# Float32r relative-bias rows and regrouped attention logits matmuls over two auxiliary PSUM banks

A Trainium2 kernel in Tile, reviewed for correctness before it was run.

## The reference

~~~python
import math
import jax, jax.numpy as jnp
from jax import lax
import numpy as np
D_MODEL = 2048
BATCH = 1
SEQ = 256
DEPTH = 2
N_A_LAYERS = (DEPTH + 1) // 2
N_B_LAYERS = DEPTH - N_A_LAYERS
RET_HEADS = 8
RET_DK = D_MODEL // RET_HEADS
RET_DV = 2 * RET_DK
RET_VDIM = RET_HEADS * RET_DV
RET_CHUNK = 128
ROPE_BASE = 10000.0
GN_EPS = 1e-5
ATT_HEADS = 16
ATT_DH = D_MODEL // ATT_HEADS
MOBA_BLOCK = 256
MOBA_TOPK = 3
MOBA_QCHUNK = 16
REL_BUCKETS = 32
REL_MAX_DIST = 1024
D_FF = 4 * D_MODEL
PLE_DIM = 256
RMS_EPS = 1e-6
NEG_INF = -1e30
kernel_name = "yoco_retention_moba_hybrid"
def rms_norm(x, g):
    xf = x.astype(jnp.float32)
    y = xf * lax.rsqrt(jnp.mean(xf * xf, axis=-1, keepdims=True) + RMS_EPS)
    return (y * g.astype(jnp.float32)).astype(x.dtype)
def rotary(x, pos):
    half = x.shape[-1] // 2
    inv = ROPE_BASE ** (-jnp.arange(half, dtype=jnp.float32) / half)
    ang = pos.astype(jnp.float32)[:, None] * inv[None, :]
    cos = jnp.cos(ang)[None, :, None, :]
    sin = jnp.sin(ang)[None, :, None, :]
    x1, x2 = x[..., :half], x[..., half:]
    return jnp.concatenate([x1 * cos - x2 * sin, x1 * sin + x2 * cos], axis=-1)
def retention(xn, w_in, w_out):
    B, S, _ = xn.shape
    C = RET_CHUNK
    nC = S // C
    proj = xn @ w_in
    q, k, v, g = jnp.split(proj, [D_MODEL, 2 * D_MODEL, 2 * D_MODEL + RET_VDIM], axis=-1)
    pos = jnp.arange(S)
    q = rotary(q.reshape(B, S, RET_HEADS, RET_DK).astype(jnp.float32), pos)
    k = rotary(k.reshape(B, S, RET_HEADS, RET_DK).astype(jnp.float32), pos) * (RET_DK ** -0.5)
    v = v.reshape(B, S, RET_HEADS, RET_DV).astype(jnp.float32)
    log_gamma = jnp.log1p(-jnp.exp2(-5.0 - jnp.arange(RET_HEADS, dtype=jnp.float32)))
    idx = jnp.arange(C)
    diff = idx[:, None] - idx[None, :]
    decay_mat = jnp.where(diff[None] >= 0,
                          jnp.exp(jnp.maximum(diff, 0)[None].astype(jnp.float32) * log_gamma[:, None, None]),
                          0.0)
    zeta = jnp.exp((C - 1 - idx)[None].astype(jnp.float32) * log_gamma[:, None])
    xi = jnp.exp((idx + 1)[None].astype(jnp.float32) * log_gamma[:, None])
    chunk_decay = jnp.exp(C * log_gamma)
    def to_chunks(t):
        return t.reshape(B, nC, C, t.shape[2], t.shape[3]).transpose(1, 0, 3, 2, 4)
    qc, kc, vc = to_chunks(q), to_chunks(k), to_chunks(v)
    scores = jnp.einsum('nbhqd,nbhkd->nbhqk', qc, kc) * decay_mat[None, None]
    intra = jnp.einsum('nbhqk,nbhke->nbhqe', scores, vc)
    def step(state, inp):
        qn, kn, vn = inp
        out = jnp.einsum('bhqd,bhde->bhqe', qn, state) * xi[None, :, :, None]
        state = state * chunk_decay[None, :, None, None] + \
            jnp.einsum('bhkd,bhke->bhde', kn * zeta[None, :, :, None], vn)
        return state, out
    state0 = jnp.zeros((B, RET_HEADS, RET_DK, RET_DV), jnp.float32)
    _, inter = lax.scan(step, state0, (qc, kc, vc))
    y = (intra + inter).transpose(1, 0, 3, 2, 4).reshape(B, S, RET_HEADS, RET_DV)
    mu = jnp.mean(y, axis=-1, keepdims=True)
    var = jnp.mean(jnp.square(y - mu), axis=-1, keepdims=True)
    y = ((y - mu) * lax.rsqrt(var + GN_EPS)).reshape(B, S, RET_VDIM)
    out = jax.nn.silu(g.astype(jnp.float32)) * y
    return out.astype(xn.dtype) @ w_out
def t5_bucket(dist):
    n = jnp.maximum(dist, 0)
    max_exact = REL_BUCKETS // 2
    nf = jnp.maximum(n, max_exact).astype(jnp.float32)
    large = max_exact + (jnp.log(nf / max_exact) / math.log(REL_MAX_DIST / max_exact)
                         * (REL_BUCKETS - max_exact)).astype(jnp.int32)
    large = jnp.minimum(large, REL_BUCKETS - 1)
    return jnp.where(n < max_exact, n, large)
def shared_kv(h, g_kv, w_kv):
    B, S, _ = h.shape
    nblk = -(-S // MOBA_BLOCK)
    s_pad = nblk * MOBA_BLOCK
    kv = rms_norm(h, g_kv) @ w_kv
    k, v = jnp.split(kv, 2, axis=-1)
    def blocks(t):
        t = t.reshape(B, S, ATT_HEADS, ATT_DH).transpose(0, 2, 1, 3)
        t = jnp.pad(t, ((0, 0), (0, 0), (0, s_pad - S), (0, 0)))
        return t.reshape(B, ATT_HEADS, nblk, MOBA_BLOCK, ATT_DH)
    k_blocks, v_blocks = blocks(k), blocks(v)
    k_means = jnp.mean(k_blocks.astype(jnp.float32), axis=3)
    return k_blocks, v_blocks, k_means
def moba_attention(xn, w_q, w_o, k_blocks, v_blocks, k_means, rel_bias):
    B, S, _ = xn.shape
    H, dh, BLK, QC = ATT_HEADS, ATT_DH, MOBA_BLOCK, MOBA_QCHUNK
    nblk = k_blocks.shape[2]
    s_pad = nblk * BLK
    nqc = s_pad // QC
    topk = min(MOBA_TOPK, nblk)
    scale = dh ** -0.5
    q = (xn @ w_q).reshape(B, S, H, dh).transpose(0, 2, 1, 3)
    q = jnp.pad(q, ((0, 0), (0, 0), (0, s_pad - S), (0, 0)))
    q_blk = jnp.arange(s_pad) // BLK
    gate = jnp.einsum('bhsd,bhnd->bhsn', q, k_means, preferred_element_type=jnp.float32)
    past = jnp.arange(nblk)[None, :] < q_blk[:, None]
    gate = jnp.where(past[None, None], gate, NEG_INF)
    _, sel = lax.top_k(gate, topk)
    valid = sel < q_blk[None, None, :, None]
    def by_chunk(t):
        t = t.reshape((B, H, nqc, QC) + t.shape[3:])
        t = jnp.moveaxis(t, 2, 1)
        return t.reshape((B * nqc, H, QC) + t.shape[4:])
    qx, selx, validx = by_chunk(q), by_chunk(sel), by_chunk(valid)
    bidx = jnp.repeat(jnp.arange(B, dtype=jnp.int32), nqc)
    cidx = jnp.tile(jnp.arange(nqc, dtype=jnp.int32), B)
    h_ar = jnp.arange(H)
    bias_t = rel_bias.T
    def chunk_attn(args):
        qc, sc, vc, b, c = args
        qpos = c * QC + jnp.arange(QC)
        blk = (c * QC) // BLK
        k_own = lax.dynamic_slice(k_blocks, (b, 0, blk, 0, 0), (1, H, 1, BLK, dh)).reshape(H, BLK, dh)
        v_own = lax.dynamic_slice(v_blocks, (b, 0, blk, 0, 0), (1, H, 1, BLK, dh)).reshape(H, BLK, dh)
        k_sel = k_blocks[b, h_ar[:, None, None], sc]
        v_sel = v_blocks[b, h_ar[:, None, None], sc]
        dist_own = qpos[:, None] - (blk * BLK + jnp.arange(BLK))[None, :]
        l_own = jnp.einsum('hqd,hkd->hqk', qc, k_own, preferred_element_type=jnp.float32) * scale
        l_own = jnp.where(dist_own[None] >= 0, l_own + bias_t[:, t5_bucket(dist_own)], NEG_INF)
        dist_sel = qpos[None, :, None, None] - (sc[..., None] * BLK + jnp.arange(BLK))
        l_sel = jnp.einsum('hqd,hqjkd->hqjk', qc, k_sel, preferred_element_type=jnp.float32) * scale
        l_sel = l_sel + bias_t[h_ar[:, None, None, None], t5_bucket(dist_sel)]
        l_sel = jnp.where(vc[..., None], l_sel, NEG_INF)
        logits = jnp.concatenate([l_own, l_sel.reshape(H, QC, topk * BLK)], axis=-1)
        probs = jax.nn.softmax(logits, axis=-1).astype(v_own.dtype)
        p_own = probs[..., :BLK]
        p_sel = probs[..., BLK:].reshape(H, QC, topk, BLK)
        return jnp.einsum('hqk,hkd->hqd', p_own, v_own) + \
            jnp.einsum('hqjk,hqjkd->hqd', p_sel, v_sel)
    out = lax.map(chunk_attn, (qx, selx, validx, bidx, cidx))
    out = out.reshape(B, nqc, H, QC, dh).transpose(0, 1, 3, 2, 4).reshape(B, s_pad, H * dh)
    return out[:, :S] @ w_o
def sq_relu_mlp(xn, w_up, w_down):
    return jnp.square(jax.nn.relu(xn @ w_up)) @ w_down
def per_layer_embed(h, p_i, g, w_up, w_gate):
    gate = jax.nn.sigmoid(rms_norm(h, g) @ w_gate)
    return (p_i @ w_up) * gate
def setup_inputs(seed: int = 0) -> dict:
    key = jax.random.key(seed)
    ks = jax.random.split(key, 20)
    f32 = jnp.float32
    def normal(k, shape, fan_in):
        return jax.random.normal(k, shape, f32) * (fan_in ** -0.5)
    def gain(k, shape):
        return 1.0 + 0.02 * jax.random.normal(k, shape, f32)
    ret_cols = 2 * D_MODEL + 2 * RET_VDIM
    return {
        "x": jax.random.normal(ks[0], (BATCH, SEQ, D_MODEL), f32),
        "p": jax.random.normal(ks[1], (DEPTH, BATCH, SEQ, PLE_DIM), f32),
        "ret_norm_g": gain(ks[2], (N_A_LAYERS, D_MODEL)),
        "ret_w_in": normal(ks[3], (N_A_LAYERS, D_MODEL, ret_cols), D_MODEL),
        "ret_w_out": normal(ks[4], (N_A_LAYERS, RET_VDIM, D_MODEL), RET_VDIM),
        "kv_norm_g": gain(ks[5], (D_MODEL,)),
        "w_kv": normal(ks[6], (D_MODEL, 2 * D_MODEL), D_MODEL),
        "att_norm_g": gain(ks[7], (N_B_LAYERS, D_MODEL)),
        "att_w_q": normal(ks[8], (N_B_LAYERS, D_MODEL, D_MODEL), D_MODEL),
        "att_w_o": normal(ks[9], (N_B_LAYERS, D_MODEL, D_MODEL), D_MODEL),
        "rel_bias": 0.5 * jax.random.normal(ks[10], (REL_BUCKETS, ATT_HEADS), f32),
        "mlp_norm_g": gain(ks[11], (DEPTH, D_MODEL)),
        "mlp_w_up": normal(ks[12], (DEPTH, D_MODEL, D_FF), D_MODEL),
        "mlp_w_down": normal(ks[13], (DEPTH, D_FF, D_MODEL), D_FF),
        "ple_norm_g": gain(ks[14], (DEPTH, D_MODEL)),
        "ple_w_up": normal(ks[15], (DEPTH, PLE_DIM, D_MODEL), PLE_DIM),
        "ple_w_gate": normal(ks[16], (DEPTH, D_MODEL, D_MODEL), D_MODEL),
        "final_norm_g": gain(ks[17], (D_MODEL,)),
    }
def reference(x, p, ret_norm_g, ret_w_in, ret_w_out, kv_norm_g, w_kv, att_norm_g, att_w_q,
              att_w_o, rel_bias, mlp_norm_g, mlp_w_up, mlp_w_down, ple_norm_g, ple_w_up,
              ple_w_gate, final_norm_g):
    h = x
    k_blocks = v_blocks = k_means = None
    for i in range(DEPTH):
        if i < N_A_LAYERS:
            h = h + retention(rms_norm(h, ret_norm_g[i]), ret_w_in[i], ret_w_out[i])
        else:
            j = i - N_A_LAYERS
            h = h + moba_attention(rms_norm(h, att_norm_g[j]), att_w_q[j], att_w_o[j],
                                   k_blocks, v_blocks, k_means, rel_bias)
        h = h + sq_relu_mlp(rms_norm(h, mlp_norm_g[i]), mlp_w_up[i], mlp_w_down[i])
        h = h + per_layer_embed(h, p[i], ple_norm_g[i], ple_w_up[i], ple_w_gate[i])
        if i == N_A_LAYERS - 1:
            k_blocks, v_blocks, k_means = shared_kv(h, kv_norm_g, w_kv)
    return rms_norm(h, final_norm_g)
_drawn_inputs = setup_inputs
def setup_inputs(seed=0):
    import zlib
    import numpy as np
    out = dict(_drawn_inputs(seed))
    spreads = {}
    factors = {'kv_norm_g': 8.0,
     'att_norm_g': 8.0,
     'mlp_norm_g': 2.77,
     'ple_norm_g': 42.32,
     'final_norm_g': 8.08}
    for name, (base, spread) in spreads.items():
        noise = np.random.default_rng([zlib.crc32(name.encode()), seed]).standard_normal(out[name].shape)
        drawn = base * np.exp(spread * noise) if base else spread * noise
        out[name] = __import__('jax').numpy.asarray(drawn.astype(out[name].dtype))
    for name, factor in factors.items():
        out[name] = (out[name] * factor).astype(out[name].dtype)
    return out
~~~

## The kernel before

This version passed the check below.

~~~python
import math
import numpy as np
import concourse.bacc as bacc
import concourse.bass as bass
import concourse.tile as tile
from concourse import mybir
from concourse.bass_utils import run_bass_kernel_spmd
F32 = mybir.dt.float32
F32R = mybir.dt.float32r
I32 = mybir.dt.int32
AF = mybir.ActivationFunctionType
ALU = mybir.AluOpType
AX = mybir.AxisListType
P = 128
S = 256
D = 2048
KD = D // P
DEPTH = 2
RH, RDK, RDV = 8, 256, 512
RV = RH * RDV
AH, DH = 16, 128
GH = 4
FF = 4 * D
FH = FF // 2
PD = 256
RMS_EPS = 1e-6
GN_EPS = 1e-5
NEG = -1e30
UC = 1024
LEAD = 4
LOOK = 3
WARM = 8
BR = 32
G_RET, G_MLP0, G_PLE0, G_KV, G_ATT, G_MLP1, G_PLE1, G_FIN = range(8)
def order_a(tiles, per, lead):
    out = [(n, u) for u in range(per) for n in range(lead)]
    return out + [(n, u) for n in range(lead, tiles) for u in range(per)]
def pack(units):
    u = units.reshape(-1, 2, P, UC).transpose(0, 2, 1, 3)
    return u
def cut_a(w, lead):
    k, n = w.shape
    per, tiles = k // UC, n // P
    u = w.reshape(per, 8, P, tiles, P).transpose(3, 0, 2, 1, 4)
    u = u.reshape(tiles, per, P, UC)
    return np.stack([u[a, b] for a, b in order_a(tiles, per, lead)])
def cut_b(w):
    k, n = w.shape
    u = w.reshape(k // 256, 2, P, n // 512, 512).transpose(3, 0, 2, 1, 4)
    return u.reshape(-1, P, UC)
def cut_d(w):
    u = w.reshape(4, 4, P, 2, 2, P).transpose(0, 3, 2, 4, 1, 5)
    return u.reshape(-1, P, UC)
class Core:
    def __init__(self, nc, tc, pools, io):
        self.nc, self.tc, self.io = nc, tc, io
        self.cp, self.wp, self.sp, self.pp = pools
        self.units, self.tasks = [], {}
        self.raws, self.ready = {}, {}
    def unit(self, src, j, mm):
        self.units.append((src, j, mm))
        return len(self.units) - 1
    def at(self, i, fn):
        self.tasks.setdefault(i, []).append(fn)
    def load(self, i):
        if i >= len(self.units):
            return
        src, j, _ = self.units[i]
        if j % 2:
            return
        t = self.wp.tile([P, 2, UC], F32, name=f"raw{i}", tag="raw", bufs=3)
        self.nc.sync.dma_start(t, self.io[src][j // 2])
        self.raws[i] = self.raws[i + 1] = t
    def conv(self, i):
        if i >= len(self.units):
            return
        raw = self.raws.pop(i)[:, self.units[i][1] % 2, :]
        wh = self.wp.tile([P, UC], F32R, name=f"wh{i}", tag="wh", bufs=LOOK + 1)
        wl = self.wp.tile([P, UC], F32R, name=f"wl{i}", tag="wl", bufs=LOOK + 1)
        self.split(wh, wl, raw)
        self.ready[i] = (wh, wl)
    def run(self):
        for fn in self.tasks.pop(-1, []):
            fn()
        for i in range(2, LOOK):
            self.conv(i)
        for i in range(len(self.units)):
            self.load(i + 6)
            self.conv(i + LOOK)
            wh, wl = self.ready.pop(i)
            self.units[i][2](wh, wl)
            for fn in self.tasks.pop(i, []):
                fn()
        while self.tasks:
            for fn in self.tasks.pop(min(self.tasks)):
                fn()
    def steps(self, i, gen, each=1):
        if not next(gen, True):
            self.at(i + 1, lambda: self.more(i + 1, gen, each))
    def more(self, i, gen, each):
        for _ in range(each):
            if next(gen, True):
                return
        self.at(i + 1, lambda: self.more(i + 1, gen, each))
    def bank(self, name, tag="mm", bufs=4):
        return self.pp.tile([P, 512], F32, name=name, tag=tag, bufs=bufs)
    def aux(self, name):
        return self.bank(name, "aux", 2)
    def slot(self, name, shape=(P, 512), dt=F32):
        return self.sp.tile(list(shape), dt, name=name, tag="s")
    def small(self, name):
        return self.wp.tile([P, S], F32, name=name, tag="small", bufs=6)
    def mm_a(self, ps, wh, wl, rhs, first, last, turned=False):
        mm = self.nc.tensor.matmul
        cut = [slice(k * P, (k + 1) * P) for k in range(8)]
        for low in (True, False) if turned else (False, True):
            for k, c in enumerate(cut):
                end = last and k == 7 and low != turned
                if low:
                    mm(ps[:, S:], wl[:, c], rhs[k][:, :S], start=False, stop=end)
                else:
                    mm(ps, wh[:, c], rhs[k], start=first and k == 0, stop=end)
    def phase_a(self, name, src, base, tiles, per, lead, rhs, evac):
        banks = {}
        for j, (n, u) in enumerate(order_a(tiles, per, lead)):
            def mm(wh, wl, n=n, u=u):
                if u == 0:
                    banks[n] = self.bank(f"{name}{n}")
                self.mm_a(banks[n], wh, wl, [rhs(u * 8 + k) for k in range(8)], u == 0, u == per - 1, u % 2 == 1)
            i = self.unit(src, base + j, mm)
            if u == per - 1:
                self.at(i, lambda n=n, i=i: self.steps(i, evac(n, banks.pop(n)), 2 if n == tiles - 1 else 1))
    def phase_d(self, name, src, rhs, evac):
        banks = {}
        for u in range(4):
            for v in range(2):
                def mm(wh, wl, u=u, v=v):
                    m = self.nc.tensor.matmul
                    for n in (2 * v, 2 * v + 1):
                        if u == 0:
                            banks[n] = self.bank(f"{name}{n}")
                        ps = banks[n]
                        for j in range(4):
                            c, x = slice((4 * (n % 2) + j) * P, (4 * (n % 2) + j + 1) * P), rhs(4 * u + j)
                            m(ps, wh[:, c], x, start=u + j == 0, stop=False)
                            m(ps[:, S:], wl[:, c], x[:, :S], start=False, stop=u == 3 and j == 3)
                i = self.unit(src, 2 * u + v, mm)
                if u == 3:
                    for n in (2 * v, 2 * v + 1):
                        self.at(i, lambda n=n, i=i: self.steps(i, evac(n, banks.pop(n))))
    def mm_b(self, ps, wh, wl, x, t, j, first, last):
        mm = self.nc.tensor.matmul
        c, a, b = slice(j * 512, (j + 1) * 512), slice(t * P, (t + 1) * P), slice(S + t * P, S + (t + 1) * P)
        mm(ps, x[:, a], wh[:, c], start=first, stop=False)
        mm(ps, x[:, a], wl[:, c], start=False, stop=False)
        mm(ps, x[:, b], wh[:, c], start=False, stop=last)
    def phase_b(self, name, src, base, per, rhs, evac):
        banks = []
        for u in range(per):
            def mm(wh, wl, u=u):
                if u == 0:
                    banks.extend(self.bank(f"{name}{t}_") for t in range(2))
                for j in range(2):
                    for t in range(2):
                        self.mm_b(banks[t], wh, wl, rhs(2 * u + j), t, j, u + j == 0, u == per - 1 and j == 1)
            i = self.unit(src, base + u, mm)
        self.at(i, lambda: evac(banks))
        return i
    def project(self, name, src, base, per, rhs, evac):
        for c in range(KD // 4):
            b = len(self.units)
            self.phase_b(f"{name}{c}_", src, base + c * per, per, rhs, lambda banks, c=c, i=b + per - 1: evac(c, banks, i))
    def split(self, dst_h, dst_l, src):
        self.nc.scalar.copy(dst_h, src)
        self.nc.vector.tensor_sub(dst_l, src, dst_h.bitcast(F32))
    def fold(self, dst, ps):
        self.nc.scalar.copy(dst, ps[:, :S])
        self.nc.vector.tensor_add(dst, dst, ps[:, S:])
    def scaled(self, n, g, src):
        t = self.slot(f"x{g}_{n}", dt=F32R)
        gs = self.g[:, g, n:n + 1]
        self.nc.scalar.activation(t[:, :S], src, AF.Copy, scale=gs)
        self.nc.vector.scalar_tensor_tensor(t[:, S:], src, gs, t[:, :S].bitcast(F32), op0=ALU.mult, op1=ALU.subtract)
        return t
    def square(self, c):
        if c == 0:
            self.ssq = self.cp.tile([P, 2, KD // 4], F32, name="ssq", tag="ssq", bufs=2)
        for t in range(2):
            self.nc.scalar.activation(self.slot("sq"), self.h[c][:, t], AF.Square, accum_out=self.ssq[:, t, c:c + 1])
    def finish(self, c, i, gains):
        self.square(c)
        st = {}
        def turn():
            for a in range(2):
                ps = st[a] = self.aux("xt")
                for b in range(2):
                    for t in range(2):
                        o, f = 2 * b + t, 2 * a + b
                        self.nc.tensor.transpose(ps[:, o * P:(o + 1) * P], self.h[c][:, t, f * P:(f + 1) * P], self.ident)
        def split(f, g, xs):
            n, b = 4 * c + f, f % 2
            xs[n] = self.scaled(n, g, st[f // 2][:, b * S:(b + 1) * S])
        self.at(i + 1, turn)
        for f in range(4):
            self.at(i + 1 + f // 2, lambda f=f: split(f, gains[0], self.xx))
            if len(gains) > 1:
                self.at(i + 3 + f, lambda f=f: split(f, gains[1], self.x2))
    def rsqrt(self, dst, src, eps, n, scale=1.0):
        v = self.nc.vector
        a = self.cp.tile([P, n], F32, name="rs_a", tag="rs_a", bufs=2)
        y = self.cp.tile([P, n], F32, name="rs_y", tag="rs_y", bufs=2)
        w = self.cp.tile([P, n], F32, name="rs_w", tag="rs_w", bufs=2)
        v.tensor_scalar(a, src, scale, eps, op0=ALU.mult, op1=ALU.add)
        v.tensor_single_scalar(y.bitcast(I32), a.bitcast(I32), 1, ALU.logical_shift_right)
        v.tensor_scalar(y.bitcast(I32), y.bitcast(I32), -1, 0x5F3759DF, op0=ALU.mult, op1=ALU.add)
        for c in (3.0, 12.0, 768.0):
            v.tensor_mul(w, y, y)
            v.tensor_mul(w, w, a)
            v.scalar_tensor_tensor(y, w, c, y, op0=ALU.subtract, op1=ALU.mult)
        if dst is None:
            return y
        v.tensor_scalar_mul(dst, y, -1.0 / 8192.0)
    def stats_a(self):
        m = self.cp.tile([P, 2], F32, name="ms", tag="ms", bufs=2)
        self.nc.vector.reduce_sum(m, self.ssq, axis=AX.X)
        self.nc.vector.tensor_scalar_mul(m, m, 1.0 / D)
        self.rn = self.cp.tile([P, 2], F32, name="rn", tag="rn", bufs=2)
        self.rsqrt(self.rn, m, RMS_EPS, 2)
    def stats_b(self):
        ps = self.aux("rb")
        for t in range(2):
            self.nc.tensor.matmul(ps[:, t * P:(t + 1) * P], self.rn[:, t:t + 1].to_broadcast([P, P]), self.ident, start=True, stop=True)
        self.rb = self.cp.tile([P, S], F32, name="rb", tag="rb", bufs=2)
        self.nc.scalar.copy(self.rb, ps[:, :S])
    def start(self):
        nc, cp, io = self.nc, self.cp, self.io
        warm = cp.tile([P, 2], F32, name="warm")
        nc.vector.memset(warm, 0.0)
        nc.scalar.activation(warm, warm, AF.Silu)
        self.warm(WARM)
        self.h = [cp.tile([P, 2, 512], F32, name=f"h{c}") for c in range(KD // 4)]
        self.xt = [self.slot("xt", (P, 2, S)) for _ in range(KD // 2)]
        self.g = cp.tile([P, 8, KD], F32, name="g")
        self.raws[0] = self.raws[1] = raw = self.wp.tile([P, 2, UC], F32, name="raw0", tag="raw", bufs=3)
        first = io["ret_in"][0]
        dma = nc.sync.dma_start
        def load_x(q):
            dma(self.xt[q], io["xt"][:, 2 * q:2 * q + 2])
        dma(self.g, io["gains"])
        load_x(0)
        dma(raw[:, 0, :256], first[:, 0, :256])
        load_x(1)
        dma(raw[:, 0, 256:], first[:, 0, 256:])
        dma(raw[:, 1], first[:, 1])
        load_x(2)
        load_x(3)
        self.raws[2] = self.raws[3] = raw2 = self.wp.tile([P, 2, UC], F32, name="raw2", tag="raw", bufs=3)
        for v in range(2):
            dma(raw2[:, v], io["ret_in"][1][:, v])
        load_x(4)
        load_x(5)
        self.load(4)
        load_x(6)
        load_x(7)
        self.ident = cp.tile([P, P], F32, name="ident")
        dma(self.ident, io["ident"])
        self.cs = cp.tile([P, 2, S], F32, name="cs")
        dma(self.cs, io["cs"])
        self.xx = {}
        wh = self.wp.tile([P, UC], F32R, name="wh0", tag="wh", bufs=LOOK + 1)
        wl = self.wp.tile([P, UC], F32R, name="wl0", tag="wl", bufs=LOOK + 1)
        for n in range(2):
            self.start_x(n)
        for c in (slice(0, 256), slice(256, 512)):
            self.split(wh[:, c], wl[:, c], raw[:, 0, c])
            if c.start == 0:
                for n in range(2, 4):
                    self.start_x(n)
        self.split(wh[:, 512:], wl[:, 512:], raw[:, 0, 512:])
        self.ready[0] = (wh, wl)
        self.conv(1)
        for n in range(4, 8):
            self.start_x(n)
    def warm(self, n):
        zero = self.slot("zero", dt=F32R)
        self.nc.vector.memset(zero.bitcast(F32), 0.0)
        ps = self.bank("warm", "y", 2)
        for _ in range(n):
            self.nc.tensor.matmul(ps, zero[:, :P], zero, start=True, stop=True)
    def start_x(self, n):
        self.xx[n] = self.scaled(n, G_RET, self.xt[n // 2][:, n % 2])
    def load_h(self, c):
        self.nc.sync.dma_start(self.h[c], self.io["xn"][:, :, c * 512:(c + 1) * 512])
    def rot_tables(self):
        r = self.rb[:, None, :].to_broadcast([P, 2, S])
        self.nc.vector.tensor_mul(self.cs, self.cs, r)
    def rotate(self, raw, name):
        v = self.nc.vector
        t1, t2 = self.slot(name + "c", (P, 2, S)), self.slot(name + "s", (P, 2, S))
        v.tensor_mul(t1, raw, self.cs[:, 0:1].to_broadcast([P, 2, S]))
        v.tensor_mul(t2, raw, self.cs[:, 1:2].to_broadcast([P, 2, S]))
        v.tensor_sub(raw[:, 0], t1[:, 0], t2[:, 1])
        v.tensor_add(raw[:, 1], t1[:, 1], t2[:, 0])
        hi, lo = self.slot(name + "h", (P, 2, S), F32R), self.slot(name + "l", (P, 2, S), F32R)
        self.split(hi, lo, raw)
        return hi, lo
    def retention(self):
        nc = self.nc
        mm = nc.tensor.matmul
        self.ot = {}
        first = len(self.units)
        for i in range(2):
            self.at(first + 2 * i, lambda i=i: [self.start_x(n) for n in range(8 + 4 * i, 12 + 4 * i)])
        for c in range(KD // 4):
            self.at(first + 1 + 2 * c, lambda c=c: self.load_h(c))
            self.at(first + 8 + c, lambda c=c: self.square(c))
        self.at(first + 12, self.stats_a)
        self.at(first + 14, self.stats_b)
        self.at(first + 14, self.rot_tables)
        for hd in range(RH):
            b, st = len(self.units), {}
            def dec(st=st, hd=hd):
                st["dec"] = self.cp.tile([P, 384], F32, name=f"dec{hd}", tag="dec", bufs=2)
                nc.sync.dma_start(st["dec"], self.io["decay"][hd])
            self.at(b, dec)
            def evac_qk(n, ps, st=st, hd=hd):
                nm = "qk"[n // 2]
                if n % 2 == 0:
                    st[nm + "r"] = self.slot(nm + "r", (P, 2, S))
                self.fold(st[nm + "r"][:, n % 2], ps)
                yield
                if n % 2:
                    for _ in range(0 if hd else 8):
                        yield
                    st[nm] = self.rotate(st.pop(nm + "r"), nm)
            if hd:
                self.phase_a(f"qk{hd}_", "ret_in", hd * 24, 4, 2, 1, lambda k: self.xx[k], evac_qk)
            else:
                self.phase_d("qk0_", "ret_in", lambda k: self.xx[k], evac_qk)
            def scores(st=st):
                ps = self.aux("sc")
                (qh, ql), (kh, kl) = st["q"], st["k"]
                for t in range(2):
                    o = ps[:, :S] if t == 0 else ps[:, S:384]
                    for i, (a, c) in enumerate(((kh, qh), (kh, ql), (kl, qh))):
                        for j in range(2):
                            mm(o, a[:, j, t * P:(t + 1) * P], c[:, j, t * P:], start=i + j == 0, stop=i == 2 and j == 1)
                s = self.slot("s", (P, 384))
                nc.vector.tensor_mul(s, ps[:, :384], st["dec"])
                sh, sl = self.slot("sh", (P, 384), F32R), self.slot("sl", (P, 384), F32R)
                self.split(sh, sl, s)
                st["s"] = (sh, sl)
            self.at(b + (11 if hd else 19), scores)
            def evac_v(banks, st=st):
                st["v"] = self.natural(banks, self.rn)
            self.phase_b(f"v{hd}_", "ret_in", hd * 24 + 8, KD // 2, lambda k: self.xx[k], evac_v)
            def values(st=st):
                vh, vl = st["v"]
                sh, sl = st["s"]
                ys = [self.bank(f"y{t}", "y", 2) for t in range(2)]
                for t in range(2):
                    ops = []
                    for c in range(t + 1):
                        o = slice(0, P) if t == 0 else (slice(P, S) if c == 0 else slice(S, 384))
                        ops += [(sh[:, o], vh[c]), (sh[:, o], vl[c]), (sl[:, o], vh[c])]
                    for i, (a, w) in enumerate(ops):
                        mm(ys[t], a, w, start=i == 0, stop=i == len(ops) - 1)
                mv = self.cp.tile([P, 2, 2], F32, name="mv", tag="mv", bufs=2)
                for t in range(2):
                    bs = self.cp.tile([P, 6], F32, name="bs", tag="bs", bufs=2)
                    nc.vector.bn_stats(bs, ys[t])
                    nc.vector.bn_aggr(mv[:, t], bs)
                r = self.cp.tile([P, 2], F32, name="gr", tag="gr", bufs=2)
                self.rsqrt(r, mv[:, :, 1], GN_EPS, 2)
                st["y"] = []
                for t in range(2):
                    y = self.slot("yn")
                    nc.vector.tensor_scalar(y, ys[t], mv[:, t, 0:1], r[:, t:t + 1], op0=ALU.subtract, op1=ALU.mult)
                    st["y"].append(y)
            self.at(b + (17 if hd else 21), values)
            def evac_g(banks, st=st):
                for t in range(2):
                    gs = self.slot("gs")
                    nc.scalar.activation(gs, banks[t], AF.Silu, scale=self.rn[:, t:t + 1])
                    nc.vector.tensor_mul(gs, gs, st["y"][t])
                    st["y"][t] = gs
            self.phase_b(f"g{hd}_", "ret_in", hd * 24 + 16, KD // 2, lambda k: self.xx[k], evac_g)
            def turn(st=st, hd=hd):
                for c in range(4):
                    self.ot[hd * 4 + c] = self.slot(f"ot{hd}_{c}", dt=F32R)
                for c in range(0, 4, 2):
                    ps = self.aux("tr")
                    for a in range(2):
                        for t in range(2):
                            nc.tensor.transpose(ps[:, (2 * a + t) * P:(2 * a + t + 1) * P], st["y"][t][:, (c + a) * P:(c + a + 1) * P], self.ident)
                    for a in range(2):
                        o = self.ot[hd * 4 + c + a]
                        nc.scalar.copy(o[:, :S], ps[:, a * S:(a + 1) * S])
                        nc.vector.tensor_sub(o[:, S:], ps[:, a * S:(a + 1) * S], o[:, :S].bitcast(F32))
            self.at(b + 25, turn)
        self.project("ret_out", "ret_out", 0, RV // 256, lambda k: self.ot[k], self.add([G_MLP0]))
    def add(self, gains):
        def evac(c, banks, i):
            for t in range(2):
                self.nc.vector.tensor_add(self.h[c][:, t], self.h[c][:, t], banks[t])
            self.finish(c, i, gains)
        return evac
    def natural(self, banks, r):
        hi, lo = [], []
        for t in range(2):
            a, b = self.slot("vh", dt=F32R), self.slot("vl", dt=F32R)
            sc = r[:, t:t + 1]
            self.nc.scalar.activation(a, banks[t], AF.Copy, scale=sc)
            self.nc.vector.scalar_tensor_tensor(b, banks[t], sc, a.bitcast(F32), op0=ALU.mult, op1=ALU.subtract)
            hi.append(a)
            lo.append(b)
        return hi, lo
    def mlp(self, layer, gains):
        nc = self.nc
        st = {}
        def scales():
            self.stats_a()
            st["r2"] = self.cp.tile([P, 2], F32, name="r2", tag="r2", bufs=2)
            nc.vector.tensor_mul(st["r2"], self.rn, self.rn)
        self.at(len(self.units) + 4, scales)
        act = {}
        for half in range(2):
            def evac_up(n, ps, half=half):
                t = self.small("t")
                self.fold(t, ps)
                s = self.small("s2")
                nc.vector.scalar_tensor_tensor(s, t, 0.0, t, op0=ALU.max, op1=ALU.mult)
                act[n] = self.slot(f"a{n}", dt=F32R)
                yield
                self.split(act[n][:, :S], act[n][:, S:], s)
            self.phase_a(f"up{half}_", f"mlp_up{layer}", half * 64, 32, 2, 1 if half else LEAD, lambda k: self.xx[k], evac_up)
            def evac_dn(c, banks, i, half=half):
                for t in range(2):
                    h = self.h[c][:, t]
                    nc.vector.scalar_tensor_tensor(h, banks[t], st["r2"][:, t:t + 1], h, op0=ALU.mult, op1=ALU.add)
                if half:
                    self.finish(c, i, gains)
            self.project(f"dn{half}_", f"mlp_dn{layer}", half * 64, FH // 256, lambda k: act[k], evac_dn)
    def ple(self, layer, gains):
        nc = self.nc
        b = len(self.units)
        st = {"up": {}}
        def hold():
            st["x"], self.xx = self.xx, {}
        self.at(b + 2, hold)
        def load_p():
            st["p"] = self.slot("p", (P, 2, S))
            nc.sync.dma_start(st["p"], self.io["pt"][layer])
        def split_p():
            st["ph"], st["pl"] = self.slot("ph", (P, 2, S), F32R), self.slot("pl", (P, 2, S), F32R)
            self.split(st["ph"], st["pl"], st.pop("p"))
        self.at(b - 10, load_p)
        self.at(b - 6, split_p)
        for c in range(4):
            def mm(wh, wl, c=c):
                for t in range(2):
                    ps = self.bank(f"pu{c}_{t}")
                    for j in range(2):
                        x = st["ph"][:, j, t * P:(t + 1) * P], st["pl"][:, j, t * P:(t + 1) * P]
                        w = wh[:, j * 512:(j + 1) * 512], wl[:, j * 512:(j + 1) * 512]
                        for n, (a, b) in enumerate(((0, 0), (0, 1), (1, 0))):
                            nc.tensor.matmul(ps, x[a], w[b], start=j + n == 0, stop=j == 1 and n == 2)
                    st["up"][c, t] = self.slot(f"pu{c}_{t}")
                    nc.scalar.copy(st["up"][c, t], ps)
            self.unit(f"ple_up{layer}", c, mm)
        self.at(b + 4, self.stats_a)
        def evac(c, banks, i):
            rn = self.rn
            def gate(t):
                s = self.slot("gt")
                nc.scalar.activation(s, banks[t], AF.Sigmoid, scale=rn[:, t:t + 1])
                nc.vector.tensor_mul(s, s, st["up"][c, t])
                nc.vector.tensor_add(self.h[c][:, t], self.h[c][:, t], s)
            def rest():
                gate(1)
                self.finish(c, i + 1, gains)
            gate(0)
            self.at(i + 1, rest)
        if gains != [G_FIN]:
            self.project(f"gt{layer}_", f"ple_gate{layer}", 0, KD // 2, lambda k: st["x"][k], evac)
            return
        self.last(st, f"ple_gate{layer}")
    def last(self, st, src):
        nc = self.nc
        per, hold = KD // 2, LOOK + 1
        b = len(self.units)
        fin = {"ssq": {}}
        def gains():
            for c in range(4):
                fin["g", c] = self.slot(f"gf{c}")
                row = self.io["gfin"]
                nc.sync.dma_start(fin["g", c], bass.AP(tensor=row.tensor, offset=row.offset + c * 512, ap=[[0, P], [1, 512]]))
        self.at(b, gains)
        def flip():
            for c in range(4):
                nc.vector.tensor_scalar_mul(fin["g", c], fin["g", c], -1.0 / 8192.0)
        self.at(b + 4, flip)
        def gate(c, t, bank, cuts=1):
            s = self.slot("gt")
            h = self.h[c][:, t]
            parts = [slice(i * 512 // cuts, (i + 1) * 512 // cuts) for i in range(cuts)]
            if c == 0:
                fin["ssq"][t] = self.cp.tile([P, 4 + t], F32, name=f"fssq{t}")
            for p in parts:
                nc.scalar.activation(s[:, p], bank[:, p], AF.Sigmoid, scale=fin["rn"][:, t:t + 1])
            if cuts > 1:
                scale(0, 1)
            for i, p in enumerate(parts):
                nc.vector.tensor_mul(s[:, p], s[:, p], st["up"][c, t][:, p])
                nc.vector.tensor_add(h[:, p], h[:, p], s[:, p])
                nc.scalar.activation(self.slot("sq")[:, p], h[:, p], AF.Square, accum_out=fin["ssq"][t][:, c + i:c + i + 1])
            if cuts == 1:
                nc.vector.tensor_mul(h, h, fin["g", c])
        def evac(c, banks, i):
            if c == 0:
                fin["rn"] = self.rn
            for t in range(2):
                gate(c, t, banks[t])
        for c in range(3):
            self.phase_b(f"gl{c}_", src, c * per, per, lambda k: st["x"][k], lambda banks, c=c: evac(c, banks, 0))
        banks, held = [], []
        def mm(wh, wl, u):
            if u == 0:
                banks.extend(self.bank(f"gl3_{t}_") for t in range(2))
            held.append((u, wh, wl))
            if per - hold <= u < per - 1:
                return
            for t in range(2):
                for v, h, l in held:
                    for j in range(2):
                        self.mm_b(banks[t], h, l, st["x"][2 * v + j], t, j, v + j == 0, v == per - 1 and j == 1)
                if u == per - 1:
                    if t:
                        gate(3, 1, banks[1], 2)
                        for c in (0, 2, 3):
                            scale(0, c)
                        norm(1)
                        for c in (0, 1, 3, 2):
                            scale(1, c)
                    else:
                        gate(3, 0, banks[0])
                        norm(0)
            held.clear()
        def norm(t):
            m = self.cp.tile([P, 1], F32, name=f"fm{t}")
            nc.vector.reduce_sum(m, fin["ssq"][t], axis=AX.X)
            fin["r", t] = self.rsqrt(None, m, RMS_EPS, 1, 1.0 / D)
        def scale(t, c):
            r = fin["r", t]
            h = self.h[c][:, t]
            if (t, c) == (1, 3):
                nc.vector.scalar_tensor_tensor(h, h, r, fin["g", c], op0=ALU.mult, op1=ALU.mult)
            elif c == 0:
                nc.vector.tensor_scalar_mul(h, h, r)
            else:
                nc.scalar.activation(h, h, AF.Copy, scale=r)
            q = nc.scalar if (t, c) == (1, 2) else nc.sync
            q.dma_start(self.io["out"][t * P:(t + 1) * P, c * 512:(c + 1) * 512], h)
        for u in range(per):
            self.unit(src, 3 * per + u, lambda wh, wl, u=u: mm(wh, wl, u))
    def bias_rows(self, i):
        nc, cp, io = self.nc, self.cp, self.io
        st = {}
        def load():
            st["rb"] = cp.tile([33, AH], F32, name="relb")
            nc.vector.memset(st["rb"][32:33], NEG)
            nc.sync.dma_start(st["rb"][:32], io["rel_bias"])
            st["oh"] = self.slot("oh", (33, 384))
            nc.sync.dma_start(st["oh"], io["onehot"])
        def rows():
            ps = self.aux("bv")
            nc.tensor.matmul(ps[:AH, :384], st["rb"], st["oh"], start=True, stop=True)
            st["bv"] = self.slot("bv", (AH, 384))
            nc.vector.tensor_copy(st["bv"], ps[:AH, :384])
        def store():
            nc.scalar.dma_start(io["bvec"], st["bv"][:, None, :].to_broadcast([AH, BR, 384]))
        self.at(i, load)
        self.at(i + 6, rows)
        self.at(i + 8, store)
    def attention(self):
        nc = self.nc
        mm = nc.tensor.matmul
        first = len(self.units)
        self.at(first + 4, self.stats_a)
        self.at(first + 6, self.stats_b)
        sc = {}
        def q_scale():
            sc["s"] = self.cp.tile([P, 2], F32, name="qs")
            nc.vector.tensor_scalar_mul(sc["s"], self.rn, DH ** -0.5)
        self.at(first + 8, q_scale)
        self.ot = {}
        for g in range(AH // GH):
            b, st = len(self.units), {}
            def table(st=st, g=g):
                st["T"] = []
                bv = self.io["bvec"]
                for j in range(0, GH, 2):
                    t = self.slot("T", (P, 2, S))
                    for q in range(0, P, BR):
                        src = bass.AP(tensor=bv.tensor, offset=bv.offset + (g * GH + j) * BR * 384 + 127 - q, ap=[[383, BR], [BR * 384, 2], [1, S]])
                        nc.sync.dma_start(t[q:q + BR], src)
                    st["T"] += [t[:, 0], t[:, 1]]
            self.at(b, table)
            def evac_k(n, ps, st=st):
                t = self.small("kt")
                self.fold(t, ps)
                yield
                yield
                nc.vector.tensor_mul(t, t, self.rb)
                x = self.slot("kx", dt=F32R)
                self.split(x[:, :S], x[:, S:], t)
                st["k", n] = x
            def evac_q(n, ps, st=st):
                t = self.small("qt")
                self.fold(t, ps)
                yield
                x = self.slot("qx", dt=F32R)
                self.split(x[:, :S], x[:, S:], t)
                st["q", n] = x
            self.phase_a(f"ak{g}_", "att", g * 24, GH, 2, LEAD if g == 0 else 1, lambda k: self.xx[k], evac_k)
            self.phase_a(f"aq{g}_", "att", g * 24 + 8, GH, 2, 1, lambda k: self.x2[k], evac_q)
            def logits(j, st=st):
                ps = self.aux("lg")
                q, k = st["q", j], st["k", j]
                for t in range(2):
                    o = ps[:, :P] if t == 0 else ps[:, P:384]
                    n = P * (t + 1)
                    qh, ql = q[:, t * P:(t + 1) * P], q[:, S + t * P:S + (t + 1) * P]
                    mm(o, qh, k[:, :n], start=True, stop=False)
                    mm(o, qh, k[:, S:S + n], start=False, stop=False)
                    mm(o, ql, k[:, :n], start=False, stop=True)
                l = self.slot("lg", (P, 384))
                mx = self.cp.tile([P, 2], F32, name="mx", tag="mx", bufs=2)
                sm = self.cp.tile([P, 2], F32, name="sm", tag="sm", bufs=2)
                for t in range(2):
                    c = slice(0, P) if t == 0 else slice(P, 384)
                    bias = st["T"][j][:, P:] if t == 0 else st["T"][j]
                    nc.vector.scalar_tensor_tensor(l[:, c], ps[:, c], sc["s"][:, t:t + 1], bias, op0=ALU.mult, op1=ALU.add)
                    nc.vector.reduce_max(mx[:, t:t + 1], l[:, c], axis=AX.X, negate=True)
                    nc.scalar.activation(l[:, c], l[:, c], AF.Exp, bias=mx[:, t:t + 1], accum_out=sm[:, t:t + 1])
                nc.vector.reciprocal(sm, sm)
                for t in range(2):
                    c = slice(0, P) if t == 0 else slice(P, 384)
                    nc.vector.tensor_scalar_mul(l[:, c], l[:, c], sm[:, t:t + 1])
                st["p", j] = l
            def turn(j, st=st):
                p = st.pop(("p", j))
                ps = self.aux("pt")
                for i, (c, o) in enumerate(((0, 0), (1, 1), (2, 2))):
                    nc.tensor.transpose(ps[:, o * P:(o + 1) * P], p[:, c * P:(c + 1) * P], self.ident)
                h, l = self.slot("ph_", (P, 384), F32R), self.slot("pl_", (P, 384), F32R)
                self.split(h, l, ps[:, :384])
                st["t", j] = (h, l)
            def evac_v(banks, st=st):
                st["v"] = self.natural(banks, self.rn)
            def values(j, st=st, g=g):
                (vh, vl), (ph, pl) = st["v"], st["t", j]
                ps = self.bank("y", "y", 2)
                c = slice(j * P, (j + 1) * P)
                for t in range(2):
                    o = ps[:, :S] if t == 0 else ps[:, P:S]
                    p = slice(0, S) if t == 0 else slice(S, 384)
                    mm(o, vh[t][:, c], ph[:, p], start=t == 0, stop=False)
                    mm(o, vh[t][:, c], pl[:, p], start=False, stop=False)
                    mm(o, vl[t][:, c], ph[:, p], start=False, stop=t == 1)
                x = self.slot(f"o{g}_{j}", dt=F32R)
                self.split(x[:, :S], x[:, S:], ps[:, :S])
                self.ot[g * GH + j] = x
            self.phase_b(f"av{g}_", "att", g * 24 + 16, KD // 2, lambda k: self.xx[k], evac_v)
            for j in range(GH):
                self.at(b + 11 + 2 * j, lambda j=j, f=logits: f(j))
                self.at(b + 15 + 2 * j, lambda j=j, f=turn: f(j))
                self.at(b + 25 + j // 2, lambda j=j, f=values: f(j))
        self.project("att_o", "att_o", 0, KD // 2, lambda k: self.ot[k], self.add([G_MLP1]))
def program(nc, io):
    with tile.TileContext(nc) as tc, tc.manual_schedule(), \
            tc.tile_pool(name="const", bufs=1) as cp, tc.tile_pool(name="w", bufs=1) as wp, \
            tc.tile_pool(name="slots", bufs=59) as sp, \
            tc.tile_pool(name="psum", bufs=1, space=bass.MemoryType.PSUM) as pp, \
            tc.tile_pool(name="dram", bufs=1, space=bass.MemoryType.DRAM) as dp:
        io["bvec"] = dp.tile([AH, BR, 384], F32, name="bvec")
        c = Core(nc, tc, (cp, wp, sp, pp), io)
        c.at(-1, c.start)
        c.retention()
        c.x2 = {}
        c.mlp(0, [G_PLE0])
        c.bias_rows(len(c.units) - 30)
        c.ple(0, [G_KV, G_ATT])
        c.attention()
        c.mlp(1, [G_PLE1])
        c.ple(1, [G_FIN])
        c.run()
def shape_constants():
    f = np.float32
    half = RDK // 2
    inv = f(10000.0) ** (-np.arange(half, dtype=f) / f(half))
    ang = np.arange(S, dtype=f)[None, :] * inv[:, None]
    cs = np.stack([np.cos(ang.astype(np.float64)), np.sin(ang.astype(np.float64))], 1).astype(f)
    lg = np.log1p(-np.exp2(-5.0 - np.arange(RH)))
    dist = np.arange(S)[None, :] - np.arange(P)[:, None]
    dec = np.where(dist >= 0, np.exp(np.maximum(dist, 0)[None] * lg[:, None, None]), 0.0) / 16.0
    dec = np.concatenate([dec, dec[:, :, :P]], 2).astype(f)
    n = np.maximum(255 - np.arange(384), 0)
    nf = np.maximum(n, 16).astype(f)
    large = 16 + (np.log(nf / f(16)) / f(math.log(1024 / 16)) * f(16)).astype(np.int32)
    bucket = np.where(n < 16, n, np.minimum(large, 31))
    bucket = np.where(np.arange(384) > 255, 32, bucket)
    onehot = (np.arange(33)[:, None] == bucket[None, :]).astype(f)
    return dict(cs=cs, decay=dec, onehot=onehot, ident=np.eye(P, dtype=f))
def kernel(x, p, ret_norm_g, ret_w_in, ret_w_out, kv_norm_g, w_kv, att_norm_g, att_w_q, att_w_o,
           rel_bias, mlp_norm_g, mlp_w_up, mlp_w_down, ple_norm_g, ple_w_up, ple_w_gate, final_norm_g):
    arr = np.asarray
    x, p, rel_bias = arr(x), arr(p), arr(rel_bias)
    gains = np.stack([arr(g) for g in (ret_norm_g[0], mlp_norm_g[0], ple_norm_g[0], kv_norm_g, att_norm_g[0],
                                       mlp_norm_g[1], ple_norm_g[1], final_norm_g)])
    w_in, w_kv, w_q = arr(ret_w_in)[0], arr(w_kv), arr(att_w_q)[0]
    parts = []
    for h in range(RH):
        q, k = h * RDK, D + h * RDK
        v, g = 2 * D + h * RDV, 2 * D + RV + h * RDV
        qk = np.concatenate([w_in[:, q:q + RDK], w_in[:, k:k + RDK]], 1)
        parts += [cut_a(qk, 1) if h else cut_d(qk), cut_b(w_in[:, v:v + RDV]), cut_b(w_in[:, g:g + RDV])]
    data = {"ret_in": pack(np.concatenate(parts))}
    parts = []
    for g in range(AH // GH):
        c = slice(g * GH * DH, (g + 1) * GH * DH)
        parts += [cut_a(w_kv[:, :D][:, c], LEAD if g == 0 else 1), cut_a(w_q[:, c], 1), cut_b(w_kv[:, D:][:, c])]
    data["att"] = pack(np.concatenate(parts))
    data["ret_out"] = pack(cut_b(arr(ret_w_out)[0]))
    data["att_o"] = pack(cut_b(arr(att_w_o)[0]))
    for i in range(DEPTH):
        up, dn = arr(mlp_w_up)[i], arr(mlp_w_down)[i]
        data[f"mlp_up{i}"] = pack(np.concatenate([cut_a(up[:, :FH], LEAD), cut_a(up[:, FH:], 1)]))
        data[f"mlp_dn{i}"] = pack(np.concatenate([cut_b(dn[:FH]), cut_b(dn[FH:])]))
        data[f"ple_up{i}"] = pack(cut_b(arr(ple_w_up)[i]))
        data[f"ple_gate{i}"] = pack(cut_b(arr(ple_w_gate)[i]))
    data["xt"] = x[0].T.reshape(KD, P, S).transpose(1, 0, 2)
    data["xn"] = x[0].reshape(2, P, D).transpose(1, 0, 2)
    data["gfin"] = arr(final_norm_g)[None]
    data["pt"] = p[:, 0].transpose(0, 2, 1).reshape(DEPTH, 2, P, S).transpose(0, 2, 1, 3)
    data["gains"] = gains.reshape(8, KD, P).transpose(2, 0, 1)
    data["rel_bias"] = rel_bias
    data.update(shape_constants())
    data = {k: np.ascontiguousarray(a) for k, a in data.items()}
    nc = bacc.Bacc("TRN2", target_bir_lowering=False, num_devices=1)
    io = {k: nc.dram_tensor(k, a.shape, F32, kind="ExternalInput").ap() for k, a in data.items()}
    io["out"] = nc.dram_tensor("out", (S, D), F32, kind="ExternalOutput").ap()
    program(nc, io)
    r = run_bass_kernel_spmd(nc, [data], core_ids=[0])
    return np.ascontiguousarray(r.results[0]["out"])[None]
~~~

## The change

The relative-bias lookup stops using plain float32 matmuls: the table is split into rounded high and low float32r parts, and the one-hot matrix, exact in float32r, is copied once, so two float32r matmuls give the rows. In the attention logits, the products of the high query part with the high and low key parts become one matmul with twice the columns, and the low query part is added to the first half only. Each query tile gets its own auxiliary bank, and the vector engine sums the two halves while applying scale and bias. The aim is fewer and wider tensor-engine instructions at the same precision.

~~~diff
--- before.py
+++ after.py
@@ -571,11 +571,18 @@
             nc.vector.memset(st["rb"][32:33], NEG)
             nc.sync.dma_start(st["rb"][:32], io["rel_bias"])
             st["oh"] = self.slot("oh", (33, 384))
             nc.sync.dma_start(st["oh"], io["onehot"])
+        def parts():
+            st["ohr"] = self.slot("ohr", (33, 384), F32R)
+            nc.scalar.copy(st["ohr"], st["oh"])
+            st["rh"], st["rl"] = (cp.tile([33, AH], F32R, name=n) for n in ("relh", "rell"))
+            self.split(st["rh"], st["rl"], st["rb"])
+        self.at(i + 4, parts)
         def rows():
             ps = self.aux("bv")
-            nc.tensor.matmul(ps[:AH, :384], st["rb"], st["oh"], start=True, stop=True)
+            nc.tensor.matmul(ps[:AH, :384], st["rh"], st["ohr"], start=True, stop=False)
+            nc.tensor.matmul(ps[:AH, :384], st["rl"], st["ohr"], start=False, stop=True)
             st["bv"] = self.slot("bv", (AH, 384))
             nc.vector.tensor_copy(st["bv"], ps[:AH, :384])
         def store():
             nc.scalar.dma_start(io["bvec"], st["bv"][:, None, :].to_broadcast([AH, BR, 384]))
@@ -624,24 +631,26 @@
                 st["q", n] = x
             self.phase_a(f"ak{g}_", "att", g * 24, GH, 2, LEAD if g == 0 else 1, lambda k: self.xx[k], evac_k)
             self.phase_a(f"aq{g}_", "att", g * 24 + 8, GH, 2, 1, lambda k: self.x2[k], evac_q)
             def logits(j, st=st):
-                ps = self.aux("lg")
                 q, k = st["q", j], st["k", j]
-                for t in range(2):
-                    o = ps[:, :P] if t == 0 else ps[:, P:384]
-                    n = P * (t + 1)
+                pss = []
+                for t in range(2):
+                    ps, n = self.aux("lg"), P * (t + 1)
                     qh, ql = q[:, t * P:(t + 1) * P], q[:, S + t * P:S + (t + 1) * P]
-                    mm(o, qh, k[:, :n], start=True, stop=False)
-                    mm(o, qh, k[:, S:S + n], start=False, stop=False)
-                    mm(o, ql, k[:, :n], start=False, stop=True)
+                    x = k if t else k.rearrange("p (a s) -> p a s", a=2)[:, :, :P]
+                    o = ps if t else ps[:, :S].rearrange("p (a s) -> p a s", a=2)
+                    mm(o, qh, x, start=True, stop=False)
+                    mm(ps[:, :n], ql, k[:, :n], start=False, stop=True)
+                    pss.append((ps[:, :n], ps[:, n:2 * n]))
                 l = self.slot("lg", (P, 384))
                 mx = self.cp.tile([P, 2], F32, name="mx", tag="mx", bufs=2)
                 sm = self.cp.tile([P, 2], F32, name="sm", tag="sm", bufs=2)
                 for t in range(2):
                     c = slice(0, P) if t == 0 else slice(P, 384)
                     bias = st["T"][j][:, P:] if t == 0 else st["T"][j]
-                    nc.vector.scalar_tensor_tensor(l[:, c], ps[:, c], sc["s"][:, t:t + 1], bias, op0=ALU.mult, op1=ALU.add)
+                    for half, rest in zip(pss[t], (bias, l[:, c])):
+                        nc.vector.scalar_tensor_tensor(l[:, c], half, sc["s"][:, t:t + 1], rest, op0=ALU.mult, op1=ALU.add)
                     nc.vector.reduce_max(mx[:, t:t + 1], l[:, c], axis=AX.X, negate=True)
                     nc.scalar.activation(l[:, c], l[:, c], AF.Exp, bias=mx[:, t:t + 1], accum_out=sm[:, t:t + 1])
                 nc.vector.reciprocal(sm, sm)
                 for t in range(2):
~~~

## The check

The check is the build for the chip, then a run in the instruction-level simulator with its race detector on. The run must end, and the outputs must be finite and agree with the reference within bounds. The ways it can end:

A. it passes
B. a data race: two accesses to the same memory (SBUF, PSUM or DRAM) that nothing orders, a PSUM bank conflict among them
C. a semaphore race: a wait that different increments can meet, or an increment or clear that is not ordered with a wait and can change what the wait sees
D. deadlock or hang: instructions wait on each other for ever, whether the build finds the cycle, the simulator stops, or the run times out
E. NaN or inf turns up in an output or on the way
F. wrong values: finite, but they differ from the reference by more than the check allows
G. a read of memory that was never written or still holds another tile's data, or an access out of bounds
H. the build refuses the kernel: no space, an operand or instruction that the hardware rules do not allow, or a check of the builder such as low-precision accumulation
I. the chip stops the program with an error

## The review, before the run

**Logits layout.** `k` holds high in columns 0–255 and low in 256–511.
- For t=0, `k.rearrange("p (a s) -> p a s", a=2)[:, :, :P]` selects high[0:128] and low[0:128]. The output view puts them in columns 0–127 and 128–255.
- For t=1, the whole tile goes to all 512 columns, which is exactly one bank.
- `mm(ps[:, :n], ql, k[:, :n], ...)` adds ql·kh to the first half, and `pss` returns `ps[:, :n]` and `ps[:, n:2 * n]`. Their sum is the old three-term product.
- The 3-D operands match (2×128 on both sides), with even, unit-step inner runs.

**Accumulation flags.** In each bank the first matmul has `start=True` and writes every column that is later read. The second accumulates onto a subset already written. The upper half never sees `stop=True`, but `phase_d` already ends with a stop on `ps[:, S:]` only, and `fold` then reads `ps[:, :S]`. On trn2 the Trainium skill's PSUM page says the stop flag has no effect. The t=0 and t=1 groups no longer share a bank, so neither start can clear the other's bits.

**PSUM slots.** The tags are mm 4, aux 2 and y 2, which makes 8 banks, unchanged. `logits` now takes both aux banks at once.
- Their readers are the vector operations in the same function, so release does not depend on any later `aux` allocation.
- At b+15 and b+17 `turn` is registered before the later `logits`. It takes one bank, and its `split` drains it.
- The earlier two-bank holder is `finish` of the last gate chunk, whose last splits run at first+6. The first `logits` is at first+11.
- No cycle appears.

**Vector combine.** The first pass writes `l = half0*s + bias`. The second writes `l = half1*s + l` in place with identical access patterns. Each instruction has one PSUM input. The mask stays near -1e30 after the second addition, so `Exp` gives zero. Tile tracks the same-engine dependency.

**Bias rows.** `oh` is loaded at i, `parts` runs at i+4, `rows` at i+6 and `store` at i+8, so the order holds.
- `ohr`, `rh` and `rl` are fully written over 33 partitions by converting engine writes, as in every other `split`.
- Row 32 holds -1e30. Its rounded part and its residual are finite, and zero or one times either stays finite. High plus low restores the table to roughly float32 accuracy.

**SBUF slots.** i is 30 units before the end of the second down projection. Live there are 32 `act` tiles, 8 new `xx` tiles, `oh`/`ohr`/`bv` and a few transients, about 45 of 59. One more short-lived slot cannot block. The logits path adds none.

**SBUF space.** Slots take 59×2048 = 120832 bytes per partition. The w pool takes 24576+16384+16384+6144 = 63488. The large constants take 24576, which makes 208896. Small constants padded to 32 bytes add about 1 KiB, and the new tables add 2×64 bytes. Against about 208 KiB usable, near 2.9 KiB remains. A coarser padding would make this tight. `relh` and `rell` have distinct names, so they do not share a tag, just as `h{c}` does not.

**Races.** All new tiles come from pools and all accesses are tracked. The DRAM `bvec` write and the table reads are unchanged. DVE may read the t=0 bank while PE fills the t=1 bank, but these are different banks.

**Least trust.** The float32r matmul with K=33 and M=16 (`st["rh"], st["ohr"]`) deserves the least trust. Every other float32r matmul here has 128 rows and 128 columns. The output starts at partition 0 and the counts 16 and 384 are even. The PSUM page says float32r forces the full column group without excluding a small M, so a refusal looks unlikely. Next is `rearrange` called directly on a tile, although `bitcast` is already called that way.

Chances: A 86%, B 2%, C 1%, D 2%, E 1%, F 2%, G 1%, H 5%, I 0%.

Forecast: A.

## The result

The version passed the check. It also gave the right result on a Trainium2 chip.

## Which parts matter

Each of these was run through the same check:

- the change without its part at lines 575 to 577 (from `def rows():`) of the kernel before: passed the check
- the change without its part at lines 643 to 643 (from `nc.vector.scalar_tensor_tensor(l[:, c], ps[:, c], sc["s"][:, t:t + 1],`) of the kernel before: gave wrong values ("output 0 (1, 256, 2048): relative error 8.236e-01 (under 2e-2 is asked for); farthest at (0, 119, 1619): -17.82225227355957 for 12.67426586151123")

## Why

The decisive point in the logits is that the bank layout and the vector reads changed together. Tile t now has its own bank: `ps, n = self.aux("lg"), P * (t + 1)`. After `mm(o, qh, x, start=True, stop=False)`, the bank's first n columns hold qh·kh and the next n hold qh·kl. The second matmul, on `ps[:, :n]`, adds ql·kh to the first part. `pss.append((ps[:, :n], ps[:, n:2 * n]))` records exactly those halves, 128+128 columns for t=0 and 256+256 for t=1.

The run with line 643 left as before shows how narrow this is. There `ps` is the bank of the last trip, t=1, for both trips of the vector loop:
- For t=0, `ps[:, c]` is columns 0–127 of that bank. These are the products of query tile 1, so the row of query 119 gets the products of query 247.
- For t=1, `ps[:, c]` is columns 128–383. That is high products for keys 128–255, then qh·kl for keys 0–127, set against key positions 0–127 and 128–255.

All these columns were written and the mask still comes from `bias`, so the result is finite. It came out with relative error 8.236e-01, farthest at row 119, which lies in query tile 0.

The two vector passes take `bias` and then `l[:, c]` from `zip(pss[t], (bias, l[:, c]))`. Bias is therefore added once, and the second pass adds its half to what the first wrote in `l`. Giving `bias` to both passes would make the second pass overwrite the first and lose the qh·kh and ql·kh products (not run).

The accumulation holds because each `start=True` write covers every column read from its bank, and the later matmul adds to a subset. One bank could not hold both tiles: 256 + 512 columns exceed 512.

Holding both `aux` banks at once is safe because of code order. The readers of both banks stand in the same function, before the next `aux` tile is first written, whether by `turn` or by the next `logits`. Moving those reads behind a later `aux` writer could make that writer wait for a release placed after it (not run).

The bias rows are independent of the logits change: without the part at lines 575 to 577 the kernel also passed. In the full version the loads come at i, `parts` at i+4, `rows` at i+6 and `store` at i+8. The one-hot holds only 0 and 1, so rounding it costs nothing. High plus low restores the table closely enough to pass, and -1e30 splits into two finite parts.

The runs do not settle how much accuracy the low half of the table or the qh·kl half adds, since neither was left out alone. They also show no speed. Per head the logits matmuls fall from six to four with the same 1152 columns, and two vector instructions are added.

## On a chip

A simulator pass leaves open the chip's own float32r rounding and the real timing of engines on PSUM banks. The Trainium skill's PSUM page says a same-bank, same-quadrant overlap of two engines is an error on hardware. Here the version also gave the right result on a Trainium2 chip; how fast it runs there is not shown.

## The review in hindsight

The forecast was right. The step that decided it was following the columns: "`pss` returns `ps[:, :n]` and `ps[:, n:2 * n]`. Their sum is the old three-term product." The run with line 643 left as before confirms that correctness depends on these reads.

The place it trusted least, the matmul with K=33 and M=16 on `st["rh"], st["ohr"]`, was accepted by build, simulator and chip. The review treated the bias rows and the logits as separate, and the run without the bias-row part agrees.

Its account of the `aux` banks skips one user between that `finish` and the first `logits`: `stats_b` at first+6 also takes one. That does not change the conclusion, since the bank is copied into `self.rb` in the same task, before the first `logits` at first+11.

## What to carry to other kernels

When products are regrouped into wider matmuls, write down for each bank which columns hold which product, and compare every later reader with that list. A reader left on the old column slices can see only written, finite data and still be wrong: the run with the old read gave a relative error of 8.236e-01 and no memory fault. When one buffer becomes one per trip, check that no later loop uses the name left over from the last trip.
